# A change to a kernel

A Trainium2 kernel in raw Bass. Each change is traced through the code before it is run; then its result is given, and at the end why.

## The inputs

From the reference program:

~~~python
D_MODEL = 1024
BATCH = 1
SEQ = 512
DEPTH = 2
HEAD_DIM = 64
N_HEADS_TOTAL = D_MODEL // HEAD_DIM
N_HEADS_A = N_HEADS_TOTAL // 4
N_HEADS_B = N_HEADS_TOTAL // 4
N_HEADS_C = N_HEADS_TOTAL // 2
N_KV_C = N_HEADS_C // 4
N_IDX_HEADS = 4
IDX_DIM = HEAD_DIM
TOPK_MAX = 256
WINDOW = 128
BLOCK = 128
ROPE_THETA = 10000.0
NORM_EPS = 1e-6
MIX_WIDTH = N_HEADS_TOTAL * HEAD_DIM
D_FF = -(-8 * D_MODEL // (3 * 256)) * 256
_COLS = (N_HEADS_A * HEAD_DIM, HEAD_DIM, HEAD_DIM,
         N_IDX_HEADS * IDX_DIM, IDX_DIM, N_IDX_HEADS,
         N_HEADS_B * HEAD_DIM, N_HEADS_B * HEAD_DIM, N_HEADS_B * HEAD_DIM,
         N_HEADS_C * HEAD_DIM, N_KV_C * HEAD_DIM, N_KV_C * HEAD_DIM)
IN_COLS = sum(_COLS)
CHUNK = 64
Q_BLOCK = 128
RMS_EPS = 1e-6
SUBLN_EPS = 1e-5
D_MIX = D_MODEL
D_FF_2 = 4 * D_MODEL
DA_WIDTH = D_MIX // 4
DA_V = 64
DA_HEADS = DA_WIDTH // DA_V
DA_QK = DA_V // 2
MLA_WIDTH = D_MIX // 4
MLA_V = 64
MLA_HEADS = MLA_WIDTH // MLA_V
MLA_NOPE = 64
def setup_inputs(seed=0):
    out = dict(first_inputs(seed))
    for name, value in second_inputs(seed + 1).items():
        if name != "x":
            out[name + "_2"] = value
    return out
def setup_inputs(seed=0):
    import zlib
    import numpy as np
    out = dict(_drawn_inputs(seed))
    spreads = {}
    factors = {'ln1': 3.907,
     'ln2': 6.288,
     'qn_a': 8.0,
     'kn_a': 8.0,
     'qn_c': 8.0,
     'kn_c': 8.0,
     'sinks': 22.199,
     'g_out': 5.52,
     'norm_g_2': 16.191,
     'diff_lambda_2': 8.0,
     'diff_subln_g_2': 200.0,
     'mla_q_norm_g_2': 64.0,
     'mla_kv_norm_g_2': 60.127,
     'conv_b_2': 60.176,
     'ssm_norm_g_2': 64.0,
     'b_ada_2': 3.57,
     'a_log_2': 2.69,
     'd_skip_2': 64.0}
    for name, (base, spread) in spreads.items():
        noise = np.random.default_rng([zlib.crc32(name.encode()), seed]).standard_normal(out[name].shape)
        drawn = base * np.exp(spread * noise) if base else spread * noise
        out[name] = jnp.asarray(drawn.astype(out[name].dtype))
    for name, factor in factors.items():
        out[name] = (out[name] * factor).astype(out[name].dtype)
    return out
~~~

## The kernel

This version passes the check below. Parts that the changes do not touch are left out, as marked.

~~~python
import math
from contextlib import ExitStack
import numpy as np
import concourse.bass as bass
from concourse import mybir
F32 = mybir.dt.float32
I32 = mybir.dt.int32
ALU = mybir.AluOpType
ACT = mybir.ActivationFunctionType
AX = mybir.AxisListType
P = 128
SEQ = 512
D = 1024
DEPTH = 2
KT = D // P
QT = SEQ // P
HD = 64
FF1 = 2816
FT1 = FF1 // P
# ... lines 20 to 26 stand in the diff
TOPK = 128
PIECE = 256
PIECES = 6 * D // PIECE
# ... lines 30 to 43 left out
HALF = SEQ // 2
# ... lines 45 to 50 left out
C_SIN = C_COS + SEQ
C_SELH = C_SIN + SEQ
# ... lines 53 to 56 left out
C_N = C_MISC + 16
# ... lines 58 to 97 left out
    def __init__(self, sem, per, base=0):
        self.sem, self.per, self.base, self.seen = sem, per, base, 0
# ... lines 100 to 104 left out
    def after(self, l, k):
        return self.sem, l * self.per + (self.base + k)
# ... lines 107 to 110 left out
        self.sem, self.n = sem, 0
# ... lines 112 to 118 left out
        self.full, self.free, self.uses = full, free, list(base)
# ... lines 120 to 126 left out
    def bank(self, l, job):
        return self.where[(l,) + job][0]
# ... lines 129 to 133 left out
    def ready(self, l, job):
        b, n = self.where[(l,) + job]
        return self.full[b], n + 1
    def taken(self, l, job):
        b, n = self.where[(l,) + job]
        return self.free[b], n + 1
MAIN = (0, 1, 2, 3)
SIDE = (4, 5, 6, 7)
PROJ, ROWS, TURN, OUT, SMALL = (0, 1), (2, 3), (4, 5), (6,), (7,)
# ... lines 143 to 147 left out
V_A, V_WI, V_B, V_C, V_N = 0, 64, 68, 324, 452
# ... lines 149 to 152 left out
    kind, h, nh, i = group
# ... lines 154 to 159 left out
    for start, end, chunks in streams:
# ... lines 161 to 179 left out
def stick_slots():
    out = []
    for s in range(4 + 4):
        slot = []
# ... lines 184 to 317 left out
        for st in steps:
# ... lines 319 to 328 left out
    kind = st[0]
# ... lines 330 to 355 left out
    if kind in ("rope", "ot", "bot"):
        return [(st, SMALL)]
    if kind in ("mg", "mp"):
# ... lines 359 to 364 left out
W_NG, W_SUBLN, W_QN, W_KVN, W_CW, W_CB, W_DSK, W_SNG, W_DTB, W_ALOG, W_LI, W_LAM = (
# ... lines 366 to 373 left out
A_Q, A_K, CQ, CKV, ZT, XRAW, XC, MQ, MK, KR = 0, 2, 4, 6, 7, 11, 17, 23, 27, 31
# ... lines 375 to 378 left out
GROUPS2 = [("m", 0, 4, 0), ("m", 0, 4, 1), ("m", 0, 2, 2), ("m", 2, 2, 2), ("m", 0, 2, 3), ("m", 2, 2, 3)]
# ... lines 380 to 391 left out
def group_slots2(groups):
    out = []
    for j in range(len(groups) + 3):
# ... lines 395 to 407 left out
        out.append([early, late])
    return out
def tile2(n):
    return [[("proj", 3)]] if n == 3 else [[("pj", n, 0)], [("pj", n, 1)], [("pj", n, 2)], [("proj", n)]]
def order2(l):
# ... lines 413 to 421 stand in the diff
    dense += [c for n in range(10, 14) for c in tile2(n)]
    dense += [[("silu", 1)]] + [[("mq", h)] for h in range(4)] + [[("mk", h)] for h in range(4)]
    dense += [[("mqr", h)] for h in range(4)] + [[("mv", i)] for i in range(QT)]
    scans = [[("dtt",)]] + [[("xd", i)] for i in range(QT)] + [[("G", g, st)] for g in range(2) for st in range(QT)]
    scans += [[("da", 0)]]
    for h in range(10):
        if h < 7:
# ... lines 429 to 438 stand in the diff
    o += woven((0.01, 1, keys), (-0.15, 0.53, [[("sz",)], [("sn", 0)], [("sn", 1)]]),
               (0.1, 1, [c for slot in slots[:NM2] for c in slot]))
    o += woven((0.25, 1, [[("wo", 0, n)] for n in range(KT)]), (-0.15, 1.07, [c for slot in slots[NM2:] for c in slot]))
    for n in range(KT):
        o += [("wo", 1, n, 0)] + ([("ys", 0, n - 1, 0)] if n else [])
# ... lines 444 to 455 left out
    o += [(s, 1, n) for s in ("ys", "yg") for n in (KT - 2, KT - 1)] + [("post", 1)]
    return o
# ... lines 458 to 470 stand in the diff
        return 512 * len((HALF1, HALF2)[blk - 1][s[0]])
    return WIDTHS[(blk, kind)]
def jobs2(st):
    kind = st[0]
# ... lines 475 to 477 left out
        return early_jobs(SETS2)
    if kind == "pj":
# ... lines 480 to 489 stand in the diff
        return [(st, OUT + SMALL)]
    if kind in ("sn", "ot"):
        return [(st, SMALL)]
    if kind == "sc":
        return [(st + ("even",), ROWS[:1]), (st + ("odd",), ROWS[1:])]
# ... lines 495 to 500 left out
    if kind in ("ns", "post"):
# ... lines 502 to 507 left out
    for n, key in enumerate(slabs):
# ... lines 509 to 522 left out
class Slabs:
# ... lines 524 to 526 left out
    def slot(self, l, key):
        return self.at[(self.block, l) + key][0]
    def ready(self, l, key):
        slot, count = self.at[(self.block, l) + key]
        return self.landed[slot], count
def build(nc, A, out):
    ctx = ExitStack()
    with ctx:
        def sb(name, shape, dt=F32):
            return ctx.enter_context(nc.sbuf_tensor(name, shape, dt))
        def sem(name):
            return ctx.enter_context(nc.semaphore(name))
        cst = sb("cst", [P, C_N])
        xT = sb("xT", [P, KT, SEQ])
        hT = sb("hT", [P, KT, SEQ])
        slots = sb("ring", [P, RING, SLOT])
        ring = slots[:, :, 0:SLAB]
        U = sb("U", [P, 32, SEQ])
        VT = sb("VT", [P, QT, 520])
        SPT = sb("SPT", [P, 6, SEQ])
        sel = sb("sel", [P, QT, SEQ])
        sqb = sb("sqb", [P, 2, SEQ])
        rb = sb("rb", [P, 2, SEQ])
        tmp = sb("tmp", [P, 2, SEQ])
# ... lines 551 to 555 left out
        cz = sb("cz", [P, KT, 32])
# ... lines 557 to 561 left out
        c4 = sb("c4", [P, LAYERS, KT])
        nw = sb("nw", [P, 2, SEQ])
        modA = sb("modA", [P, 2, KT])
        csc = sb("csc", [P, 2, KT])
        vec = sb("vec", [P, V2_N])
# ... lines 567 to 573 stand in the diff
        sm = sb("sm", [P, 48])
        bank = [ctx.enter_context(nc.psum_tensor(f"bank{i}", [P, SEQ], F32)) for i in range(8)]
        stage = [sel[:, 2 * j:2 * j + 2, :].rearrange("p (k a) n -> p k (a n)", k=1).rearrange(
            "p o (k n) -> p (o k) n", k=KT // 2) for j in range(2)]
        acc = [nw[:, 0, 0:PIECE], nw[:, 0, PIECE:2 * PIECE]]
        first = [nw[:, 1, 0:HALF], nw[:, 1, HALF:SEQ]]
# ... lines 580 to 592 left out
        def weights(blk, l, u, n):
            halves = (HALF1, HALF2)[blk - 1]
            key = slab_of(blk, u)
            c0, kp = chunk(halves, u)
            slot = (sl1, sl2)[blk - 1].slot(l, key)
# ... lines 598 to 620 left out
        ident = cst[:, C_IDENT:C_IDENT + P]
# ... lines 622 to 626 left out
        flat_p = yB[:, :, :].rearrange("p a b -> p (a b)")
# ... lines 628 to 632 left out
        tri = [0, 512, 896, 1152, 1280]
# ... lines 634 to 637 left out
        XQ = U[:, 0:8, :]
        statA = vec[:, 40:168].rearrange("p (a n) -> p a n", a=4)
        statB = vec[:, 168:192].rearrange("p (a n) -> p a n", a=2)
# ... lines 641 to 647 stand in the diff
            o = onat[t % 2]
            if c == "m":
                return t, o[:, 0:HD * nh].rearrange("p (h d) -> p h d", h=nh)
# ... lines 651 to 653 left out
        full = [sem(f"bank_full{i}") for i in range(8)]
        free = [sem(f"bank_free{i}") for i in range(8)]
        landed = [sem(f"slab_landed{i}") for i in range(RING)]
        held = sem("held")
        cst_in, small_in, ident_in, tables_in = sem("cst_in"), sem("small_in"), sem("ident_in"), sem("tables_in")
        cz_clear, cz_ready = sem("cz_clear"), sem("cz_ready")
# ... lines 660 to 665 stand in the diff
        x_turned, out_ready = sem("x_turned"), (sem("out_ready0"), sem("out_ready1"))
        pool_order = Chain(sem("pool_order"))
        dve_order, act_order = Chain(sem("dve_order")), Chain(sem("act_order"))
        def sig(name, per, base=0):
            return Signal(sem(name), per, base)
        s1 = dict(
# ... lines 672 to 683 left out
            un=sig("out_normed", len(GROUPS1)),
# ... lines 685 to 688 left out
        first1, first2 = Signal(sem("first_squares"), KT), Signal(sem("first_squares_2"), KT, -KT)
        macc = sem("mod_summed")
        folded = sem("mod_folded")
        mt1, mt2 = Signal(folded, 1), Signal(folded, 1, DEPTH)
        taken = sem("mod_taken")
        mu1, mu2 = Signal(taken, 1), Signal(taken, 1, DEPTH)
        mland = [sem("mod_landed0"), sem("mod_landed1")]
# ... lines 696 to 699 left out
        sl1, sl2 = Slabs(1, landed), Slabs(2, landed)
        block = ctx.enter_context(nc.Block())
        bk2 = plan_banks(STEPS2, jobs2, full, free, bk1.uses)
        s2 = dict(
            mod=sig("mod_ready_2", 1), lexp=sig("lambda_exp", 2), lam=sig("lambda_products", 2),
            sq=sig("norm_squares_2", 2 * KT), rstd=sig("norm_rstd_2", 6), xn=sig("norm_scaled_2", 3 * KT),
            h=sig("h_ready_2", 3 * KT), psq=sig("squares_2", len(SUMS2)),
            sqr=sig("squares_read_2", sum(1 for _, last in SUMS2 if not last)),
            prs=sig("part_rstd_2", 4), hn=sig("part_normed_2", 7), mr=sig("mla_roped", 5),
            cv=sig("convolved", 6), silu=sig("silu_done_2", 10), dt=sig("dt_steps", 5),
# ... lines 710 to 716 stand in the diff
            ua=sig("hidden_squared", FT2), ut=sig("hidden_turned_2", FT2 // 2),
            yd=sig("y_done", NQ),
        )
# ... lines 720 to 724 left out
        pos_in = sem("pos_in")
        @block.sync
        def _(sp):
            sp.dma_start(small[:, :], A["small"]).then_inc(small_in, 16)
            sp.dma_start(cst[:, 0:2 * P], A["consts"][:, 0:2 * P]).then_inc(ident_in, 16)
            sp.dma_start(cst[:, C_MISC:C_N], A["consts"][:, C_MISC:C_N]).then_inc(cst_in, 16)
# ... lines 731 to 736 left out
            for n, (blk, l, kind, s) in enumerate(ALL_SLABS):
                if n >= RING:
                    b0, l0, k0, s0 = ALL_SLABS[n - RING]
                    sp.wait_ge(*(bk1 if b0 == 1 else bk2).ready(l0, (LAST1 if b0 == 1 else LAST2)[(k0, s0)]))
# ... lines 741 to 764 left out
        def _(pool):
# ... lines 766 to 792 left out
            for l in range(DEPTH):
                for st in STEPS1[l]:
# ... lines 795 to 823 left out
                    elif kind == "xs" and 1 <= st[1] < KT - 2:
# ... lines 825 to 828 left out
                        pool.tensor_tensor(hT[:, 0, :], hT[:, 0, :], hT[:, k, :], ALU.add).then_inc(*s1["xa"].up())
                    elif kind == "S":
                        slab_sums(1, l, FFN1.index(st[1:]))
                if l == 0:
                    pool.wait_ge(mod_rest, 1)
                    pool.dma_start(posi[64:96, :], A["positions_2"].broadcast_to([32, SEQ])).then_inc(pos_in, 16)
# ... lines 835 to 840 left out
                pool.tensor_tensor(total[:, c], sqb[:, NS2 % 2, c] if n == 1 else total[:, c], sqb[:, (NS2 + n) % 2, c],
                                   ALU.add).then_inc(*s2["sa"].up())
            for l in range(DEPTH):
# ... lines 844 to 850 stand in the diff
                    for n in range(1, KT):
                        add_squares(l, w, n)
                for n in range(len(FFN2)):
# ... lines 854 to 857 left out
        def _(pe):
            pe.wait_ge(ident_in, 16)
            pe.wait_ge(x_in, 16)
            for t in range(KT):
# ... lines 862 to 864 left out
                mm.then_inc(full[t], 1)
            def gemm(dst, lhs, rhs, n, ready=None):
                for k in range(n):
                    if ready:
                        pe.wait_ge(*ready(k))
                    mm = pe.matmul(dst, lhs(k), rhs(k), start=(k == 0), stop=(k == n - 1))
                return mm
# ... lines 872 to 874 left out
            def strassen(blk, l, u, n, landed_at, sums_at, left_at):
# ... lines 876 to 880 left out
                def part(j, c, lhs, rhs, begin, end, ready=None):
# ... lines 882 to 887 left out
                first, last = opens(u), closes(u)
# ... lines 889 to 922 left out
            def first_pair(blk, l, rest):
# ... lines 924 to 927 left out
                def part(n, j, c, lhs, rhs, end, ready):
# ... lines 929 to 956 left out
            for l in range(DEPTH):
                for st in STEPS1[l]:
# ... lines 959 to 964 left out
                    done = (full[home], 1) if home is not None else None
# ... lines 966 to 980 left out
                    elif kind == "mg":
                        sl = st[1]
                        pe.wait_ge(*sl1.ready(l, ("mod", sl)))
                        w8 = ring[:, sl1.slot(l, ("mod", sl)), :].rearrange("p (k n) -> p k n", k=KT)
# ... lines 985 to 1010 left out
                    elif kind in ("pj", "proj"):
                        n = st[1]
                        part = st[2] if kind == "pj" else 3
                        name, col = SLAB_OF_TILE[n]
                        key = (name, 0)
                        b = bk1.bank(l, ("proj", n))
                        pe.wait_ge(*sl1.ready(l, key))
                        w8 = ring[:, sl1.slot(l, key), :].rearrange("p (k n) -> p k n", k=KT)
# ... lines 1019 to 1025 left out
                    elif kind == "projv":
                        i = st[1]
                        pe.wait_ge(*sl1.ready(l, ("v", 0)))
                        w8 = ring[:, sl1.slot(l, ("v", 0)), 0:KT * V_N].rearrange("p (k n) -> p k n", k=KT)
# ... lines 1030 to 1150 left out
            for l in range(DEPTH):
                for st in STEPS2[l]:
# ... lines 1153 to 1158 left out
                    done = (full[home], 1) if home is not None else None
                    if kind == "mm":
                        mod_product(mt2.after(l, 1), dst).then_inc(*done)
# ... lines 1162 to 1174 left out
                    elif kind == "ns":
                        if st[1] == 0 and l == 0:
                            mm = closing_sums(DEPTH - 1, dst)
                        else:
                            c = SIDES[st[2]] if st[1] else slice(0, SEQ)
                            for k in range(KT):
# ... lines 1181 to 1213 stand in the diff
                        for k in q:
                            pe.wait_ge(*s2["psq"].after(l, k + 1))
                            mm = pe.matmul(dst[:, :], ones, sqb[:, k % 2, :], start=(k == q[0]), stop=(k == q[-1]))
                            mm.then_inc(*(done if k == q[-1] else s2["sqr"].up()))
                    elif kind in ("kr", "mqr"):
                        t = KR if kind == "kr" else MQ + st[1]
                        pe.wait_ge(*bk2.taken(l, ("proj", 3) if kind == "kr" else ("mq", st[1])))
                        pe.sem_inc(held, 1)
                        pe.matmul(dst[64:96, :], cst[64:96, C_ROTM + 64:C_ROTM + 96], U[64:96, t, :], start=True,
                                  stop=True).then_inc(*done)
                    elif kind in ("mq", "mk", "mv"):
                        base = ring[:, sl2.slot(l, ("mix", 0)), :]
                        pe.wait_ge(*sl2.ready(l, ("mix", 0)))
                        if kind == "mq":
# ... lines 1228 to 1230 left out
                            gemm(dst[0:96, :], lambda k: w[:, k, 96 * h:96 * h + 96], lambda k: U[:, CQ + k, :],
                                 2).then_inc(*done)
                        elif kind == "mk":
                            h = st[1]
                            pe.wait_ge(*s2["hn"].after(l, 3))
                            pe.matmul(dst[0:64, :], base[:, 768 + P * h:768 + P * h + 64], U[:, CKV, :],
                                      start=True, stop=True).then_inc(*done)
                        else:
                            i = st[1]
                            v = base[:, 768:1280].rearrange("p (h c) -> p h c", h=4)[:, :, 64:128]
                            pe.wait_ge(*s2["hn"].after(l, 3))
                            pe.matmul(dst[:, 0:256].rearrange("p (h c) -> p h c", h=4),
                                      U[:, CKV, P * i:P * i + P], v, start=True, stop=True).then_inc(*done)
# ... lines 1244 to 1250 stand in the diff
                        c, h0, nh, i = GROUPS2[g]
                        n = P * (i + 1)
                        banks = [bk2.bank(l, st + (name,)) for name in ("even", "odd")]
                        if c == "m":
                            pe.wait_ge(*s2["mr"].after(l, 5))
                            pe.wait_ge(*bk2.taken(l, ("mk", 3)))
                            for hh in range(nh):
# ... lines 1258 to 1261 left out
                                if hh >= nh - 2:
                                    mm.then_inc(full[b], 1)
                        else:
                            pe.wait_ge(*bk2.taken(l, ("proj", 17)))
# ... lines 1266 to 1290 left out
                    elif kind == "pv":
                        g = st[1]
                        c, h0, nh, i = GROUPS2[g]
                        if c == "m":
                            pe.wait_ge(*bk2.taken(l, ("mv", QT - 1)))
                        for part in range(len(chunks_of(GROUPS2[g]))):
                            pe.wait_ge(*bk2.taken(l, ("tp", g, part)))
# ... lines 1298 to 1303 left out
                        mm.then_inc(*done)
                    elif kind == "ot":
                        g = st[1]
                        pe.wait_ge(*s2["un"].after(l, g + 1))
# ... lines 1308 to 1310 left out
                        mm.then_inc(*done)
                    elif kind == "xd":
                        pe.wait_ge(*s2["silu"].after(l, 6))
                        for t in range(4):
                            mm = pe.transpose(dst[:, P * t:P * t + P], U[:, XC + t, P * st[1]:P * st[1] + P], ident)
                        mm.then_inc(*done)
                    elif kind == "G":
                        _, g, s = st
# ... lines 1319 to 1339 stand in the diff
                        if n == 0 and s == 0:
                            pe.wait_ge(*s2["hn"].after(l, 7))
                        elif n == 0 and st[3] == 0:
                            for g in TURNS2:
                                pe.wait_ge(*bk2.taken(l, ("ot", g)))
                        pe.wait_ge(*sl2.ready(l, ("wo", s)))
# ... lines 1346 to 1349 left out
                        gemm(dst[:, c], lambda k: w4[:, k, P * n:P * n + P], lambda k: right[k][:, c], 4).then_inc(*done)
                    elif kind == "post":
# ... lines 1352 to 1358 left out
                        mm.then_inc(*done)
# ... lines 1360 to 1369 left out
        def _(act):
# ... lines 1371 to 1381 left out
            for l in range(DEPTH):
# ... lines 1383 to 1385 left out
                for st in STEPS1[l]:
                    kind = st[0]
                    home = bk1.bank(l, st) if bk1.has(l, st) else None
                    src = bank[home] if home is not None else None
                    freed = (free[home], 1) if home is not None else None
# ... lines 1391 to 1575 left out
            for l in range(DEPTH):
# ... lines 1577 to 1599 left out
                for st in STEPS2[l]:
                    kind = st[0]
                    home = bk2.bank(l, st) if bk2.has(l, st) else None
                    src = bank[home] if home is not None else None
                    freed = (free[home], 1) if home is not None else None
# ... lines 1605 to 1612 left out
                    elif kind == "xq":
                        _, k, s = st
                        act.wait_ge(*s2["xh"].after(l, KT * s + k + 1))
                        act.wait_ge(*bk2.ready(l, ("wo", 1, KT - 1, s)))
                        act.activation(hT[:, k, SIDES[s]], xT[:, k, SIDES[s]], ACT.Square).then_inc(*s2["sq"].up())
# ... lines 1618 to 1629 left out
                    elif kind == "proj":
                        n = st[1]
                        act.wait_ge(*bk2.ready(l, st))
                        if n < 3:
                            squares(n, src[:, :])
                        p = slice(64, 96) if n == 3 else slice(0, P)
# ... lines 1636 to 1642 stand in the diff
                        root(st, 0, 1.0 / P, eps, s2["prs"].up())
                    elif kind == "mq":
                        act.wait_ge(*bk2.ready(l, st))
                        act.activation(U[0:96, MQ + st[1], :], src[0:96, :], ACT.Copy).then_inc(*freed)
                    elif kind == "mk":
                        act.wait_ge(*bk2.ready(l, st))
                        act.activation(U[0:64, MK + st[1], :], src[0:64, :], ACT.Copy).then_inc(*freed)
                    elif kind == "mv":
                        act.wait_ge(*bk2.ready(l, st))
                        act.activation(VT[:, st[1], W_MV:W_MV + 256], src[:, 0:256], ACT.Copy).then_inc(*freed)
                    elif kind == "dt":
                        act.wait_ge(*s2["dt"].after(l, 2))
                        act.activation(dtu[:, :, :], dtu[:, :, :], ACT.Exp).then_inc(*act_order.up())
                        act.wait_ge(*act_order.last())
                        act.activation(dtu[:, :, :], dtu[:, :, :], ACT.Ln, bias=ones[:, 0:1]).then_inc(
# ... lines 1658 to 1664 stand in the diff
                            for t in range(6):
                                act.activation(U[:, XC + t, :], U[:, XC + t, :], ACT.Silu).then_inc(*s2["silu"].up())
                        else:
                            for t in range(4):
                                act.wait_ge(*bk2.taken(l, ("proj", 10 + t)))
                                act.activation(U[:, ZT + t, :], U[:, ZT + t, :], ACT.Silu).then_inc(*s2["silu"].up())
# ... lines 1671 to 1708 left out
                    elif kind == "on" and GROUPS2[st[1]][0] == "d":
# ... lines 1710 to 1715 left out
                        act.activation(stat[:, 0:nh], stat[:, 0:nh], ACT.Exp, scale=-0.5).then_inc(*s2["ur"].up())
                    elif kind == "ot":
# ... lines 1718 to 1727 left out
                        ins.then_inc(*freed)
                    elif kind == "G":
                        _, g, s = st
                        act.wait_ge(*bk2.ready(l, st))
                        act.activation(flat_x[:, 1280 * g + tri[s]:1280 * g + tri[s + 1]], src[:, P * s:SEQ],
# ... lines 1733 to 1742 stand in the diff
                            act.wait_ge(*s2["sz"].after(l, 2 * g + t + 1))
                            squares(3 + 2 * g + t, U[:, XC + 2 * g + t, :])
                        act.wait_ge(*s2["hn"].after(l, 3))
                        root(st, g, 1.0 / 256, eps, s2["prs"].up())
                    elif kind == "wo" and st[1] == 0:
                        n = st[2]
                        act.wait_ge(*bk2.ready(l, st))
                        act.activation(U[:, Y0[n], :], src[:, :], ACT.Copy).then_inc(*freed)
# ... lines 1751 to 1755 left out
                    elif kind == "ys":
                        w, n = st[1:3]
                        if w == 0:
                            s = st[3]
                            act.wait_ge(*s2["wd"].after(l, KT * s + n + 1))
# ... lines 1761 to 1788 left out
        def _(dve):
# ... lines 1790 to 1881 left out
            for l in range(DEPTH):
# ... lines 1883 to 1888 left out
                for st in STEPS1[l]:
                    kind = st[0]
                    home = bk1.bank(l, st) if bk1.has(l, st) else None
                    src = bank[home] if home is not None else None
                    freed = (free[home], 1) if home is not None else None
# ... lines 1894 to 2136 left out
            for l in range(DEPTH):
# ... lines 2138 to 2140 left out
                for st in STEPS2[l]:
                    kind = st[0]
                    home = bk2.bank(l, st) if bk2.has(l, st) else None
                    src = bank[home] if home is not None else None
                    freed = (free[home], 1) if home is not None else None
# ... lines 2146 to 2208 left out
                    elif kind in ("kr", "mqr"):
# ... lines 2210 to 2214 left out
                        dve.tensor_tensor(nw[64:96, 1, :], src[64:96, :], tab[64:96, 1, :], ALU.mult).then_inc(
# ... lines 2216 to 2222 left out
                    elif kind == "dt":
                        for i in range(QT):
                            dve.wait_ge(*bk2.taken(l, ("projv", i)))
# ... lines 2226 to 2229 left out
                        dve.scalar_tensor_tensor(dtu[:, :, :], dtt[:, :, :], -1.0, dtt[:, :, :], ALU.mult,
                                                 ALU.min).then_inc(*s2["dt"].up())
                        dve.wait_ge(*s2["dt"].after(l, 3))
                        dve.scalar_tensor_tensor(dtt[:, :, :], dtt[:, :, :], 0.0, dtu[:, :, :], ALU.max,
                                                 ALU.add).then_inc(*s2["dt"].up())
                        dve.wait_ge(*s2["dt"].after(l, 4))
                        link(dve.tensor_scalar(sm[:, 8:16], sm[:, 8:16], -1.0, None, ALU.mult))
                        dve.tensor_tensor(dta[:, :, :], dtt[:, :, :],
                                          sm[:, 8:16].unsqueeze(1).broadcast_to([P, QT, 8]),
                                          ALU.mult).then_inc(*s2["dt"].up())
                    elif kind == "conv":
                        t = st[1]
                        dve.wait_ge(*bk2.taken(l, ("proj", t if t >= 4 else t + 6)))
                        x, a = U[:, XRAW + t, :], U[:, XC + t, :]
                        def tap(j):
                            return vec[:, W_CW + 6 * j + t:W_CW + 6 * j + t + 1]
                        link(dve.tensor_scalar(a, x, tap(3), vec[:, W_CB + t:W_CB + t + 1], ALU.mult, ALU.add))
# ... lines 2247 to 2252 left out
                    elif kind == "sc":
# ... lines 2254 to 2258 left out
                        if g >= 2:
                            for part in range(len(chunks_of(GROUPS2[g - 2]))):
                                dve.wait_ge(*bk2.ready(l, ("tp", g - 2, part)))
# ... lines 2262 to 2321 left out
                    elif kind == "on":
# ... lines 2323 to 2332 left out
                        dve.tensor_tensor(o, o, r.unsqueeze(2).broadcast_to([P, nh, HD]), ALU.mult).then_inc(*s2["un"].up())
                    elif kind == "wo" and st[1] == 1:
# ... lines 2335 to 2337 left out
                        dve.wait_ge(*bk2.taken(l, ("wo", 0, n)))
                        dve.tensor_tensor(y, y, src[:, c], ALU.add).then_inc(*freed)
                        dve.wait_ge(*bk2.taken(l, st))
                        dve.sem_inc(*s2["wd"].up())
                    elif kind == "xu":
# ... lines 2343 to 2347 left out
                        dve.tensor_tensor(xT[:, k, c], xT[:, k, c], y, ALU.add).then_inc(*s2["xh"].up())
                    elif kind == "xd":
                        i = st[1]
                        dve.wait_ge(*bk2.ready(l, st))
                        dve.tensor_tensor(sel[:, i, :].rearrange("p (h d) -> p h d", h=8),
                                          src[:, :].rearrange("p (h d) -> p h d", h=8),
                                          dtt[:, i, :].unsqueeze(2).broadcast_to([P, 8, HD]),
# ... lines 2355 to 2383 stand in the diff
                    elif kind == "sn":
                        g = st[1]
# ... lines 2386 to 2397 left out
            for i in range(QT):
                b = 2 * i + 1
                dve.wait_ge(full[b], final[b] + 1)
# ... lines 2401 to 2409 left out
def slab(inputs, blk, l, kind, s):
    def cols(name, *spans):
        return tiled(np.concatenate([inputs[name][l][:, a:b] for a, b in spans], axis=1))
    if kind == "mod":
        return tiled(inputs["w_mod"][l][:, 512 * s:512 * s + 512])
    if blk == 1:
# ... lines 2416 to 2427 left out
        if kind == "gu":
            both = np.concatenate([inputs["w_gate"][l][:, 256 * s:256 * s + 256], inputs["w_up"][l][:, 256 * s:256 * s + 256]],
                                  axis=1)
# ... lines 2431 to 2439 stand in the diff
        return cols("w_in_2", (1696, 2208))
    if kind == "z":
        return cols("w_in_2", (1184, 1696))
    if kind == "aqk":
# ... lines 2444 to 2487 left out
    for n, (blk, l, kind, s) in enumerate(ALL_SLABS):
# ... lines 2489 to 2500 left out
~~~

## The check

Each version is built for the chip and then run in the instruction-level simulator with its race detector on. The run must end, and the outputs must be finite and agree with the reference within bounds. A version can fail by a data race, a semaphore race, a deadlock, NaN or inf, wrong values, a read of memory that it has not written, or a refusal by the build. The simulator fills memory that was never written with NaN and refuses most reads of bytes that still belong to an earlier tile.

## Change 1, to the kernel above

~~~diff
--- before.py
+++ after.py
@@ -20,7 +20,7 @@
 FF2 = 4096
 FT2 = FF2 // P
 SLAB = 4096
-SLOT = SLAB + 64
+SLOT = SLAB
 RING = 2
 NEG = -1.0e30
 TAKEN = -3.0e38
@@ -413,9 +413,9 @@
     o = [("nq",), ("prep",), ("ns", 0), ("nh", 0)]
     for n in range(6, 10):
         o += [st for c in tile2(n) for st in c] + [("conv", n - 6)]
-    for n in (4, 5):
-        o += [st for c in tile2(n) for st in c] + [("conv", n)]
-    o += [("projv", 0), ("projv", 1), ("projv", 2), ("projv", 3), ("dt",), ("silu", 0)]
+    o += [st for c in tile2(4) for st in c] + [("conv", 4)]
+    o += [("projv", 0), ("projv", 1), ("projv", 2), ("projv", 3)]
+    o += [st for c in tile2(5) for st in c] + [("conv", 5), ("dt",), ("silu", 0)]
     dense = [c for n in range(4) for c in tile2(n)]
     dense[8] += [("cqss",)]
     dense += [[("kvss",), ("kr",)]]
@@ -429,10 +429,10 @@
             scans.append([("da", h + 1)])
         if h < 8:
             scans += [[("scan", h, st)] for st in range(QT)]
-        if 0 <= h - 1 < 8:
-            scans.append([("y", h - 1)])
-        if 0 <= h - 2 < 8:
-            scans.append([("yo", h - 2)])
+        if h >= 2 and h % 2 == 0:
+            scans.append([("y", (h - 2) // 2)])
+        if h >= 3 and h % 2 == 1:
+            scans.append([("yo", (h - 3) // 2)])
     o += woven((0.03, 1.1, dense), (0.1, 0.93, scans))
     slots = group_slots2(range(len(GROUPS2)))
     keys = [c for n in range(14, 18) for c in tile2(n)]
@@ -458,13 +458,13 @@
 STEPS2 = [order2(l) for l in range(DEPTH)]
 SLABS2 = ([("xbc", 0), ("bv", 0), ("cq", 0), ("z", 0), ("mix", 0), ("aqk", 0)]
           + [("wo", s) for s in range(2)] + ffn_slabs(2))
-LAST2 = {("xbc", 0): ("proj", 9), ("bv", 0): ("projv", 3), ("cq", 0): ("proj", 3), ("z", 0): ("proj", 13),
+LAST2 = {("xbc", 0): ("proj", 9), ("bv", 0): ("projv", 3), ("cq", 0): ("proj", 2), ("z", 0): ("proj", 13),
          ("mix", 0): ("mv", 3), ("aqk", 0): ("proj", 17)}
 LAST2.update({("wo", 0): ("wo", 0, KT - 1), ("wo", 1): ("wo", 1, KT - 1, 1)})
 LAST2.update({slab_of(2, u): product(u, 3) for u in FFN2 if closes(u)})
 LAST2[slab_of(2, FFN2[1])] = product(FFN2[1], 2)
 WIDTHS = {(1, "mod"): SLAB, (1, "qi"): SLAB, (1, "v"): KT * V_N, (1, "kq"): SLAB, (1, "qa"): SLAB, (1, "qb"): SLAB,
-          (1, "wo"): SLAB, (1, "gu"): SLAB, (2, "cq"): KT * 416, (2, "bv"): SLOT, (2, "mix"): 1280,
+          (1, "wo"): SLAB, (1, "gu"): SLAB, (2, "cq"): SLAB, (2, "bv"): KT * (P + 296), (2, "mix"): 1280,
           (2, "xbc"): SLAB, (2, "z"): SLAB, (2, "aqk"): SLAB, (2, "wo"): SLAB, (2, "gu"): SLAB}
 def width(blk, kind, s):
     if kind == "dn":
@@ -480,10 +480,8 @@
         return [(("proj", st[1]), PROJ)] if st[2] == 0 else []
     if st == ("proj", 3) or kind in ("projv", "mq", "mk", "mv", "wo"):
         return [(st, PROJ)]
-    if kind == "da":
-        return [(st, ROWS[:1])]
     if kind in ("xd", "G"):
-        return [(st, ROWS[1:])]
+        return [(st, ROWS)]
     if kind == "y":
         return [(st, TURN)]
     if kind in ("cqss", "kvss", "kr", "mqr", "dtt"):
@@ -567,7 +565,8 @@
         m8 = sb("m8", [P, 8])
         statD = cz[:, 0:4, :]
         yB = sb("yB", [P, 4, SEQ])
-        dtf = nw[0:8, 0, :]
+        krt = sb("krt", [P, QT, 32])
+        dtf = nw[:, 0, :]
         dtt = cz[:, 4, :].rearrange("p (i h) -> p i h", i=QT)
         dta = cz[:, 5, :].rearrange("p (i h) -> p i h", i=QT)
         dtu = cz[:, 6, :].rearrange("p (i h) -> p i h", i=QT)
@@ -641,7 +640,11 @@
         row2 = [sel[:, 2 * j:2 * j + 2, :].rearrange("p a b -> p (a b)") for j in range(2)]
         flat_x = U[:, XRAW:XRAW + 6, :].rearrange("p a b -> p (a b)")
         flat_m = SPT[:, :, :].rearrange("p a b -> p (a b)")
-        mixing = [flat_m[:, 0:1280], flat_m[:, 1280:2560], flat_p[:, 0:1280]]
+        def mixing(h, s):
+            w = (flat_m[:, 0:1280], flat_m[:, 1280:2560], flat_p[:, 0:1280])
+            if h % 4 < 3:
+                return w[h % 4][:, tri[s]:tri[s + 1]]
+            return flat_m[:, 2560:3072] if s == 0 else flat_p[:, 768 + tri[s]:768 + tri[s + 1]]
         def out_of(g):
             c, h0, nh, i = GROUPS2[g]
             t = turn_of(g)
@@ -660,6 +663,7 @@
         mod_row = sem("mod_row")
         mod_rest = sem("mod_rest")
         x_in = sem("x_in")
+        decays_in = [sem("decays_in0"), sem("decays_in1")]
         out_done = sem("out_done")
         pos_ready = sem("pos_ready")
         c_exp, c_ready = sem("c_exp"), sem("c_ready")
@@ -710,7 +714,7 @@
             sc=sig("scores_masked_2", len(GROUPS2)), ex=sig("exp_done_2", len(GROUPS2)),
             pr=sig("weights_combined", len(GROUPS2) - NM2), uq=sig("out_squares_2", len(GROUPS2) - NM2),
             uv=sig("out_mean_2", len(GROUPS2) - NM2), ur=sig("out_rstd_2", len(GROUPS2) - NM2),
-            un=sig("out_normed_2", len(GROUPS2)), yo=sig("scan_outputs", 8), wd=sig("mixed", 2 * KT), xh=sig("x_half_ready", 2 * KT),
+            un=sig("out_normed_2", len(GROUPS2)), yo=sig("scan_outputs", 4), wd=sig("mixed", 2 * KT), xh=sig("x_half_ready", 2 * KT),
             m=sig("mixing_ready", 32), dc=sig("decays_ready", 32), sz=sig("gated", 4),
             x=sig("x_ready_2", KT), yg=sig("y_gated", KT),
             sx=sig("slab_sums_2", len(FFN2)), ud=sig("chunk_done_2", len(OPEN2)), sa=sig("squares_added", 3 * (KT - 1) - 2), ht=sig("h_turned_2", 16),
@@ -844,7 +848,7 @@
                 for h in range(8):
                     for s in range(QT):
                         g = 1280 * (h // 4)
-                        x = mixing[h % 3][:, tri[s]:tri[s + 1]]
+                        x = mixing(h, s)
                         pool.wait_ge(*s2["dc"].after(l, QT * h + s + 1))
                         pool.tensor_tensor(x, x, flat_x[:, g + tri[s]:g + tri[s + 1]], ALU.mult).then_inc(*s2["m"].up())
                 for w in range(2):
@@ -1181,33 +1185,33 @@
                                 pe.wait_ge(*(s2["sq"].after(l, KT * st[2] + k + 1) if st[1] else first2.after(l, k + 1)))
                                 mm = pe.matmul(dst[:, c], ones, hT[:, k, c], start=(k == 0), stop=(k == KT - 1))
                         mm.then_inc(*done)
+                    elif st == ("proj", 3):
+                        pe.wait_ge(*bk2.taken(l, ("projv", QT - 1)))
+                        pe.sem_inc(held, 1)
+                        for i in range(QT):
+                            mm = pe.matmul(dst[64:96, P * i:P * i + P], krt[:, i, :], ident, start=True, stop=True)
+                        mm.then_inc(*done)
                     elif kind in ("pj", "proj"):
                         n = st[1]
                         first = max(b for b in (0, 4, 6, 10, 14) if b <= n)
-                        key = ({0: "cq", 4: "bv", 6: "xbc", 10: "z", 14: "aqk"}[first], 0)
-                        c = P * (n - first)
-                        w = ring[:, sl2.slot(l, key), 0:{"bv": 2048}.get(key[0], WIDTHS[(2, key[0])])].rearrange(
-                            "p (k n) -> p k n", k=KT)
+                        key = ({0: "cq", 4: "bv", 6: "xbc", 10: "z", 14: "aqk"}[first] if n != 5 else "cq", 0)
+                        c = P * (n - first) if n != 5 else 3 * P
+                        w = ring[:, sl2.slot(l, key), 0:KT * P if n == 4 else SLAB].rearrange("p (k n) -> p k n", k=KT)
                         pe.wait_ge(*sl2.ready(l, key))
-                        if n == 3:
-                            pe.sem_inc(held, 1)
-                            gemm(dst[64:96, :], lambda k: w[:, k, c:c + 32], lambda k: hT[:, k, :],
-                                 KT).then_inc(*done)
-                        else:
-                            part = st[2] if kind == "pj" else 3
-                            b = bk2.bank(l, ("proj", n))
-                            for k in (2 * part, 2 * part + 1):
-                                if n == 6:
-                                    pe.wait_ge(*s2["h"].after(l, k + 1))
-                                mm = pe.matmul(bank[b][:, :], w[:, k, c:c + P], hT[:, k, :], start=(k == 0),
-                                               stop=(k == KT - 1))
-                            if part == 3:
-                                mm.then_inc(full[b], 1)
+                        part = st[2] if kind == "pj" else 3
+                        b = bk2.bank(l, ("proj", n))
+                        for k in (2 * part, 2 * part + 1):
+                            if n == 6:
+                                pe.wait_ge(*s2["h"].after(l, k + 1))
+                            mm = pe.matmul(bank[b][:, :], w[:, k, c:c + P], hT[:, k, :], start=(k == 0),
+                                           stop=(k == KT - 1))
+                        if part == 3:
+                            mm.then_inc(full[b], 1)
                     elif kind == "projv":
                         i = st[1]
                         pe.wait_ge(*sl2.ready(l, ("bv", 0)))
-                        w8 = slots[:, sl2.slot(l, ("bv", 0)), 2048:SLOT].rearrange("p (k n) -> p k n", k=KT)
-                        gemm(dst[:, 0:264], lambda k: hT[:, k, P * i:P * i + P], lambda k: w8[:, k, 0:264],
+                        w8 = slots[:, sl2.slot(l, ("bv", 0)), KT * P:KT * (P + 296)].rearrange("p (k n) -> p k n", k=KT)
+                        gemm(dst[:, 0:296], lambda k: hT[:, k, P * i:P * i + P], lambda k: w8[:, k, 0:296],
                              KT).then_inc(*done)
                     elif kind in ("cqss", "kvss", "sn"):
                         q = [n for n, (job, _) in enumerate(SUMS2) if job == st]
@@ -1244,7 +1248,8 @@
                     elif kind == "dtt":
                         pe.wait_ge(*s2["dt"].after(l, 5))
                         for i in range(QT):
-                            mm = pe.transpose(dst[0:8, P * i:P * i + P], dta[:, i, :], ident)
+                            mm = pe.matmul(dst[:, P * i:P * i + P], dta[:, i, :].unsqueeze(1).broadcast_to([P, 16, 8]),
+                                           ident, start=True, stop=True)
                         mm.then_inc(*done)
                     elif kind == "sc":
                         g = st[1]
@@ -1319,21 +1324,15 @@
                         p = slice(64 * g, 64 * g + 64)
                         pe.matmul(dst[:, P * s:SEQ], U[p, BC, P * s:P * s + P], U[p, CC, P * s:SEQ], start=True,
                                   stop=True).then_inc(*done)
-                    elif kind == "da":
-                        h = st[1]
+                    elif kind == "y":
+                        t = st[1]
+                        pe.wait_ge(*s2["m"].after(l, 8 * t + 8))
                         pe.sem_inc(held, 1)
-                        if h == 0:
-                            pe.wait_ge(*bk2.taken(l, ("dtt",)))
-                            pe.sem_inc(held, 1)
-                        pe.matmul(dst[:, :], cst[0:8, C_SELH + P * h:C_SELH + P * h + P], dtf[:, :], start=True,
-                                  stop=True).then_inc(*done)
-                    elif kind == "y":
-                        h = st[1]
-                        p = slice(HD * (h % 2), HD * (h % 2) + HD)
                         for s in range(QT):
-                            pe.wait_ge(*s2["m"].after(l, 4 * h + s + 1))
-                            mm = pe.matmul(dst[p, P * s:SEQ], sel[:, s, HD * h:HD * h + HD],
-                                           mixing[h % 3][:, tri[s]:tri[s + 1]], start=(s == 0), stop=(s == QT - 1))
+                            for h in (2 * t, 2 * t + 1):
+                                p = slice(HD * (h % 2), HD * (h % 2) + HD)
+                                mm = pe.matmul(dst[p, P * s:SEQ], sel[:, s, HD * h:HD * h + HD],
+                                               mixing(h, s), start=(s == 0), stop=(s == QT - 1))
                         mm.then_inc(*done)
                     elif kind == "wo":
                         s, n = st[1:3]
@@ -1636,7 +1635,8 @@
                         act.activation(U[p, PROJ2[n], :], src[p, :], ACT.Copy).then_inc(*freed)
                     elif kind == "projv":
                         act.wait_ge(*bk2.ready(l, st))
-                        act.activation(VT[:, st[1], 0:264], src[:, 0:264], ACT.Copy).then_inc(*freed)
+                        act.activation(VT[:, st[1], 0:264], src[:, 0:264], ACT.Copy)
+                        act.activation(krt[:, st[1], :], src[:, 264:296], ACT.Copy).then_inc(*freed)
                     elif kind == "cqss":
                         root(st, 1, 1.0 / 256, eps, s2["prs"].up())
                     elif kind == "kvss":
@@ -1658,7 +1658,7 @@
                             *s2["dt"].up())
                     elif kind == "dtt":
                         act.wait_ge(*bk2.ready(l, st))
-                        act.activation(dtf[:, :], src[0:8, :], ACT.Copy).then_inc(*freed)
+                        act.activation(dtf[:, :], src[:, :], ACT.Exp).then_inc(*freed)
                     elif kind == "silu":
                         if st[1] == 0:
                             act.wait_ge(*s2["cv"].after(l, 6))
@@ -1733,10 +1733,11 @@
                                        ACT.Copy).then_inc(*freed)
                     elif kind == "da":
                         h = st[1]
-                        act.wait_ge(*bk2.ready(l, st))
                         if h >= 2:
                             act.wait_ge(*s2["dc"].after(l, 4 * (h - 1)))
-                        act.activation(tmp[:, h % 2, :], src[:, :], ACT.Exp).then_inc(*freed)
+                        else:
+                            act.wait_ge(*bk2.taken(l, ("dtt",)))
+                        act.dma_start(tmp[:, h % 2, :], dtf[h:P:8, :].unsqueeze(1).broadcast_to([16, 8, SEQ])).then_inc(decays_in[h % 2], 16)
                     elif kind == "sn":
                         g = st[1]
                         for t in range(2):
@@ -2355,29 +2356,27 @@
                                           ALU.mult).then_inc(*freed)
                     elif kind == "scan":
                         _, h, s = st
-                        dve.wait_ge(*bk2.taken(l, ("da", h)))
-                        if h >= 3:
-                            dve.wait_ge(*bk2.ready(l, ("y", h - 3)))
+                        dve.wait_ge(decays_in[h % 2], 16 * (4 * l + h // 2 + 1))
+                        if h >= 4:
+                            dve.wait_ge(*bk2.ready(l, ("y", (h - 4) // 2)))
                         if s == 0 and h % 4 == 0:
                             for j in range(QT):
                                 dve.wait_ge(*bk2.taken(l, ("G", h // 4, j)))
-                        x = mixing[h % 3][:, tri[s]:tri[s + 1]]
+                        x = mixing(h, s)
                         dve.sem_inc(held, 1)
                         dve.tensor_tensor_scan(x, tmp[:, h % 2, P * s:SEQ], cst[:, C_DELTA:C_DELTA + SEQ - P * s], 0.0,
                                                ALU.mult, ALU.add).then_inc(*s2["dc"].up())
                     elif kind == "yo":
-                        h = st[1]
-                        p = slice(HD * (h % 2), HD * (h % 2) + HD)
-                        b = bk2.bank(l, ("y", h))
-                        dve.wait_ge(*bk2.ready(l, ("y", h)))
-                        dve.scalar_tensor_tensor(U[p, XC + h // 2, :], U[p, XC + h // 2, :],
-                                                 vec[p, W_DSK + h // 2:W_DSK + h // 2 + 1], bank[b][p, :],
-                                                 ALU.mult, ALU.add).then_inc(free[b], 1)
-                        dve.wait_ge(*bk2.taken(l, ("y", h)))
+                        t = st[1]
+                        b = bk2.bank(l, ("y", t))
+                        dve.wait_ge(*bk2.ready(l, ("y", t)))
+                        dve.scalar_tensor_tensor(U[:, XC + t, :], U[:, XC + t, :], vec[:, W_DSK + t:W_DSK + t + 1],
+                                                 bank[b][:, :], ALU.mult, ALU.add).then_inc(free[b], 1)
+                        dve.wait_ge(*bk2.taken(l, ("y", t)))
                         dve.sem_inc(*s2["yo"].up())
                     elif kind == "sz":
                         for t in range(4):
-                            dve.wait_ge(*s2["yo"].after(l, 2 * t + 2))
+                            dve.wait_ge(*s2["yo"].after(l, t + 1))
                             dve.wait_ge(*s2["silu"].after(l, 6 + t + 1))
                             dve.tensor_tensor(U[:, XC + t, :], U[:, XC + t, :], U[:, ZT + t, :],
                                               ALU.mult).then_inc(*s2["sz"].up())
@@ -2431,9 +2430,9 @@
             return tiled(both)
         return down_slab(inputs["w_down"][l], HALF1[s[0]], s[1])
     if kind == "cq":
-        return cols("w_in_2", (768, 1184))
+        return cols("w_in_2", (768, 1152), (2336, 2464))
     if kind == "bv":
-        return np.concatenate([cols("w_in_2", (2208, 2464)), cols("w_in_2", (512, 768), (2464, 2472))], axis=1)
+        return np.concatenate([cols("w_in_2", (2208, 2336)), cols("w_in_2", (512, 768), (2464, 2472), (1152, 1184))], axis=1)
     if kind == "mix":
         return np.concatenate([cols("w_uq_2", (0, 384)), cols("w_ukv_2", (0, 512))], axis=1)
     if kind == "xbc":
~~~

### Trace

1. Hunks in diff order.
- `SLOT`: 4160 to 4096 floats.
- `order2`: tile 5 moves behind `projv`; `y` and `yo` drop from eight steps per layer to four.
- `LAST2`/`WIDTHS`: `cq` ends at `("proj", 2)`, width 4096; `bv` is 8*424 = 3392.
- `jobs2`: `da` loses its bank; `xd`/`G` take banks 2 and 3.
- Buffers: new `krt` [128,4,32]; `dtf` becomes all of `nw[:, 0, :]`; `mixing(h, s)` has four places over `flat_m`/`flat_p`.
- Semaphores: two `decays_in`; `yo` has 4 per layer.
- Pool: the new `mixing`.
- PE: `proj 3` turns `krt`; tile 5 reads `cq`; `projv` is 296 wide; `dtt` replicates heads; `y` takes two heads.
- ACT: second copy in `projv`; Exp in `dtt`; `da` is a DMA.
- DVE: `scan`, `yo`, `sz` counts.
- Host: `cq` and `bv` columns.

2. Slabs. `cq` holds 384+128 = 512 columns, times KT = 4096. Tile 5 uses `c = 3 * P`, columns 384..511, which are 2336:2464, formerly the second half of `bv`'s 2208:2464. `bv` holds 8*128 = 1024 followed by 8*(256+8+32) = 2368, total 3392. `projv` slices 1024:3392 and rearranges to n = 296. The kr columns 1152:1184 land at 264:296, as ACT reads them. Tile 4 reads 0:1024. These agree. Space: the ring loses 2*64*4 = 512 bytes per partition; `krt` adds 4*32*4 = 512. Net change is zero.

3. Could tile 5 deadlock on the two-slot ring? `cq` is third, so it needs the slot of `xbc`, released by `("proj", 9)`, issued earlier. `z` needs the slot of `bv`, released by `("projv", 3)`, also before tile 5. `cq` is last read by tile 2, in `dense`, after tile 5; `LAST2` names `("proj", 2)`. `silu 0` waits for six convolutions, the moved one before it. No cycle.

4. `krt`. ACT writes `VT[:, i, 0:264]` without an increment and then `krt` with `freed`. Does that increment cover the first copy? The Trainium skill (TensorE) calls ACT's queue strict FIFO, and the increment sits on the later engine instruction; both read the bank before it is freed. PE waits `taken(l, ("projv", QT - 1))` before `krt[:, i, :]` is stationary: K = 128 tokens, M = 32, N = 128, output partitions 64..95. Each of four matmuls starts anew on disjoint columns; none accumulates further, so clearing written bits harms nothing. `U[64:96, KR]` is copied from the same partitions as before. Layer 1's write follows PE's later `projv` result, issued after layer 0's reads.

5. `dtt`. The stationary is `dta[:, i, :]` as [128,16,8] with step 0 in the middle: 128 columns, column m carrying head m%8. With `ident`, `dst[m, 128i+t]` is `dta[t, i, m%8]`. All 128 partitions are written, then Exp fills `dtf`. Partition is dim 0 and the repeat is a free-dimension step, so the operand form holds.

6. `da` DMA. Source `dtf[h:P:8]` has 16 partitions h, h+8, ..., repeated 8 times; destination `tmp[:, h%2, :]` has 128 rows. Row 8a+b receives `dtf[8a+h]`, head h. Counts are 16*8*512 = 128*512. Is the source mis-addressed? Dim 0 steps partitions; the later dims have step 0 and 1 within the partition. The DMA page permits a source that repeats, and the destination names each element once. The differing ranks are equal in elements; the Trainium skill does not state a refusal for that.

7. `decays_in`. Scan waits `16 * (4 * l + h // 2 + 1)`: h=0,l=0 16; h=3,l=0 32 on the odd one; h=6,l=0 64; h=0,l=1 80; h=7,l=1 128. Each parity has four DMAs per layer. Could two share a semaphore in flight? DMA h waits `dc` 4*(h-1), which is the last scan of head h-2, and that scan waited for DMA h-2. So no. The same wait protects `tmp` from overwrite. For h=0 and 1 the wait on `dtt` taken orders Exp before the read; DVE's older work is behind `dt` 5. Across layers the layer-1 `dt` follows layer-0 scans on DVE.

8. Does wider `dtf` meet other users of `nw[:, 0]`? `acc` shares rows 0..7 already, but a partition-limited user is the real question: `kr`/`mqr` run beside the scans and print `nw[64:96, 1, :]`, plane 1. Lines 2210 to 2214 and 2216 to 2222 are left out, so a plane-0 use there is undecided. The printed access does not overlap.

9. `mixing`. h%4 = 0 and 1 cover `flat_m` 0..2559; 2 covers `flat_p` 0..1279; 3 has `flat_m` 2560..3071 for s=0 (512 wide) and `flat_p` 768+512 = 1280 through 768+1280 = 2048. SPT holds 3072, `yB` 2048: disjoint and in bounds. Reuse: h=4 and 5 wait `ready(y 0)`, h=6 and 7 wait `ready(y 1)`, the readers of heads 0/1 and 2/3. Pool multiplies finish before `y`, through `m`.

10. Order of scans and `y`. Loop h=2 appends `y 0` after scans of head 2; h=3 `yo 0`; h=8 `y 3`; h=9 `yo 3`. `y t` waits `m` 8t+8, heads through 2t+1, already issued: t=0 needs 8, t=3 needs 32. Scan 6 needs `y 1`, appended at h=4. No cycle. `da` h+1 precedes scans h and needs scans h-1 only.

11. `y` bank. Two groups interleave in one bank: even head on partitions 0..63, odd on 64..127. Does the second `start` clear the first? The PSUM page puts the zero region at bank times written quadrants, so groups in different quadrants are independent. s=0 writes all 512 columns of each half, later s adds to a suffix. One `full` increment is on the last matmul; matmuls complete in program order, and the differing column tiles share no row-tile conflict.

12. `yo` reads all 128 partitions of the bank with U and `vec` at partition 0, only one PSUM tensor input. Four increments match per = 4, and `sz` waits t+1. `da` needs no bank now, and its printed ACT and DVE waits on that job are replaced together.

13. Later writers of SPT in the attention phase sit behind PE products issued after `y 3`, so the enlarged use of plane 5 closes there for the printed paths. Other aliases of `yB` are in left-out lines.

14. No printed fault remains. The riskiest access is the DMA from `dtf` into `tmp`; it closes by `act.wait_ge(*s2["dc"].after(l, 4 * (h - 1)))` and the scan's wait on `decays_in`. Remaining doubt lies with unseen uses of `nw` plane 0 and `yB`, and the DMA's rank mismatch. The forecast is a pass.

Verdict before the run: it passes the check (chance of passing: 73 in 100).

### Result

The version was refused by the build.

~~~text
AssertionError: matmul: the stationary operand (lhsT) lowers to [[256, 128], [0, 16], [1, 8]], which must be a [K, M] pattern with exactly one free dimension (got 3 dims including the partition dim); slice or rearrange lhsT so its free dims merge (the compiler back end: "RHS AP can only have one free dimension")
  line 2498, in kernel: build(nc, A, out)
  line 861, in build: @block.tensor
  line 1251, in _: mm = pe.matmul(dst[:, P * i:P * i + P], dta[:, i, :].unsqueeze(1).broadcast_to([P, 16, 8]),
~~~

## Trying a fix

The message belongs to the `dtt` matmul. Its stationary, `dta[:, i, :].unsqueeze(1).broadcast_to([P, 16, 8])`, lowers to 128 partitions, 16 repeats of step 0 and 8 heads of step 1. Steps 0 and 1 cannot merge into one run of 128, and a stationary may have exactly one free dimension. The change replaced an 8-column transpose by this view; trace step 5 checked only that the repeat is not a partition step. The repair can supply 128 real columns per token block, column m holding head m % 8. DVE can write them where `dta` is computed. The four blocks need 512 floats, which is `nw[:, 0, :]`: `dtf` takes that plane only after these matmuls. `krt[:, i, :]` in `proj 3` already has one free dimension.

~~~diff
--- before.py
+++ after.py
@@ -569,5 +569,5 @@
         dtf = nw[:, 0, :]
         dtt = cz[:, 4, :].rearrange("p (i h) -> p i h", i=QT)
-        dta = cz[:, 5, :].rearrange("p (i h) -> p i h", i=QT)
+        dta = nw[:, 0, :].rearrange("p (i n) -> p i n", i=QT)
         dtu = cz[:, 6, :].rearrange("p (i h) -> p i h", i=QT)
         sm = sb("sm", [P, 48])
@@ -1249,6 +1249,5 @@
                         pe.wait_ge(*s2["dt"].after(l, 5))
                         for i in range(QT):
-                            mm = pe.matmul(dst[:, P * i:P * i + P], dta[:, i, :].unsqueeze(1).broadcast_to([P, 16, 8]),
-                                           ident, start=True, stop=True)
+                            mm = pe.matmul(dst[:, P * i:P * i + P], dta[:, i, :], ident, start=True, stop=True)
                         mm.then_inc(*done)
                     elif kind == "sc":
@@ -2236,7 +2235,12 @@
                         dve.wait_ge(*s2["dt"].after(l, 4))
                         link(dve.tensor_scalar(sm[:, 8:16], sm[:, 8:16], -1.0, None, ALU.mult))
-                        dve.tensor_tensor(dta[:, :, :], dtt[:, :, :],
-                                          sm[:, 8:16].unsqueeze(1).broadcast_to([P, QT, 8]),
-                                          ALU.mult).then_inc(*s2["dt"].up())
+                        for i in range(QT):
+                            ins = dve.tensor_tensor(dta[:, i, :].rearrange("p (a h) -> p a h", h=8),
+                                                    dtt[:, i, :].unsqueeze(1).broadcast_to([P, 16, 8]),
+                                                    sm[:, 8:16].unsqueeze(1).broadcast_to([P, 16, 8]), ALU.mult)
+                            if i < QT - 1:
+                                link(ins)
+                            else:
+                                ins.then_inc(*s2["dt"].up())
                     elif kind == "conv":
                         t = st[1]
~~~

Each `dta[:, i, :]` is now one run of 128 floats, and `dt` still counts five. `ready` of `dtt` orders the Exp over `dtf` after all four matmuls; layer 1's DVE write follows scans that waited for layer 0's DMAs. No space is added. The plane is used earlier than before, so an unseen user of `nw[:, 0, :]` could race. The larger doubt is the `da` DMA, whose source has three dimensions and whose destination has two, and which the refusal may have hidden. Chance of passing: 60 in 100.

The patched version passed the check.

The run confirms that real columns in `nw[:, 0, :]` satisfy the builder and that the `da` DMA, the forecast's larger doubt, passes with unlike ranks. It names no race over the plane's earlier use; the patched version was not run on a chip. The patch cures the fault and keeps the change. It leaves plane 5 of `cz` unused for `dta` and orders three writes to disjoint columns through `link`, which no run tested alone. The definition of `link` is left out, so that ordering is inferred from its name and use, and the code shown cannot rule out other users of `nw[:, 0, :]` on left-out lines.

## Why change 1 failed

The rule comes from the builder: a stationary operand is a [K, M] pattern, and its free dimensions must merge into one. Two of them with counts above 1 merge only where the outer step equals the inner step times the inner count, here 1 times 8; a repeat of step 0 in front of a run of step 1 does not meet that. Before the change, `pe.transpose(dst[0:8, P * i:P * i + P], dta[:, i, :], ident)` took 8 adjacent floats per partition, already one free dimension.

On a chip. The build refuses this version, so no program exists and nothing reaches a chip.

The trace in hindsight. Step 5 went wrong: "Partition is dim 0 and the repeat is a free-dimension step, so the operand form holds." It tested where partitions come from and assumed that any free pattern suits a stationary operand. Listing the [step, count] pairs and asking whether the outer step is 8 would have decided it. The printed neighbours hint at the rule: stationary slices such as `w[:, k, c:c + P]` and `krt[:, i, :]` each have one free dimension, while the many-dimensional `v` in `mv` is the moving operand.

Step 14 is false where it says "No printed fault remains", since the refused line stands in the diff. It consequently ranked the DMA from `dtf` as the riskiest access; its form is unchanged in the patched version, which passed. Step 8 is incomplete: `acc` holds `nw[:, 0, 0:PIECE]`, which covers all 128 partitions, so the widened `dtf` shares every partition with `acc`, not rows 0..7 alone.

To carry over. When a change gives a matmul a broadcast or rearranged stationary operand, write out its [step, count] pairs and check that the free ones merge into a single dimension; a step-0 repeat in front of a contiguous run of more than one element does not merge and needs another form, such as real columns written beforehand.
